# Earlier prefetch of the first weight chunks, later loads of cached values, head tables and states, and one semaphore per gated-activation load

A Trainium2 kernel in raw Bass, reviewed for correctness before it was run.

## The reference

~~~python
import math
import jax
import jax.numpy as jnp
from jax import lax
import numpy as np
D_MODEL = 2048
BATCH = 1
SEQ = 512
DEPTH = 2
DEC_BATCH = 8
DEC_SEQ = 8
PAST_LEN = 2048
PAGE_SIZE = 128
N_MIXERS = 2
NORM_EPS = 1e-6
DA_HEAD_DIM = 128
DA_V_DIM = 2 * DA_HEAD_DIM
DA_HEADS = D_MODEL // DA_V_DIM
DA_QK_WIDTH = DA_HEADS * 2 * DA_HEAD_DIM
DA_WIDTH = DA_HEADS * DA_V_DIM
DA_LAYER_INDEX = 1
LAMBDA_INIT = 0.8 - 0.6 * math.exp(-0.3 * (DA_LAYER_INDEX - 1))
Q_BLOCK = 128
RET_HEADS = 8
RET_K_DIM = D_MODEL // RET_HEADS
RET_V_DIM = 2 * RET_K_DIM
RET_QK_WIDTH = RET_HEADS * RET_K_DIM
RET_WIDTH = RET_HEADS * RET_V_DIM
RET_CHUNK = 128
ROPE_BASE = 10000.0
kernel_name = 'hybrid_diffattn_retention_step'
def rms_norm(x, w):
    xf = x.astype(jnp.float32)
    y = xf * lax.rsqrt(jnp.mean(xf * xf, axis=-1, keepdims=True) + NORM_EPS)
    return (y * w.astype(jnp.float32)).astype(x.dtype)
def head_rms_norm(x):
    return x * lax.rsqrt(jnp.mean(x * x, axis=-1, keepdims=True) + NORM_EPS)
def alibi_slopes():
    return jnp.exp2(-8.0 * jnp.arange(1, DA_HEADS + 1, dtype=jnp.float32) / DA_HEADS)
def retention_log_decay():
    return jnp.log1p(-jnp.exp2(-5.0 - jnp.arange(RET_HEADS, dtype=jnp.float32)))
def rotate(x, pos):
    half = x.shape[-1] // 2
    inv_freq = 1.0 / (ROPE_BASE ** jnp.linspace(0.0, 1.0, half, dtype=jnp.float32))
    ang = pos.astype(jnp.float32)[:, None] * inv_freq[None, :]
    cos = jnp.cos(ang)[None, :, None, :]
    sin = jnp.sin(ang)[None, :, None, :]
    xf = x.astype(jnp.float32)
    x1, x2 = xf[..., :half], xf[..., half:]
    return jnp.concatenate([x1 * cos - x2 * sin, x1 * sin + x2 * cos], axis=-1)
def diff_lambda(lq1, lk1, lq2, lk2):
    f = jnp.float32
    return (jnp.exp(jnp.sum(lq1.astype(f) * lk1.astype(f)))
            - jnp.exp(jnp.sum(lq2.astype(f) * lk2.astype(f))) + LAMBDA_INIT)
def diff_attn_project(h, w_in):
    b, s, _ = h.shape
    proj = h @ w_in
    q = proj[..., :DA_QK_WIDTH].reshape(b, s, DA_HEADS, 2, DA_HEAD_DIM)
    k = proj[..., DA_QK_WIDTH:2 * DA_QK_WIDTH].reshape(b, s, DA_HEADS, 2, DA_HEAD_DIM)
    v = proj[..., 2 * DA_QK_WIDTH:2 * DA_QK_WIDTH + DA_WIDTH].reshape(b, s, DA_HEADS, DA_V_DIM)
    g = proj[..., 2 * DA_QK_WIDTH + DA_WIDTH:]
    return q, k, v, g
def diff_attn_prompt(q, k, v, lam, slopes):
    b, s, nh, _, d = q.shape
    nb = s // Q_BLOCK
    scale = d ** -0.5
    qb = q.reshape(b, nb, Q_BLOCK, nh, 2, d).transpose(1, 0, 2, 3, 4, 5)
    pos_k = jnp.arange(s, dtype=jnp.int32)
    def block(args):
        q_blk, blk = args
        pos_q = blk * Q_BLOCK + jnp.arange(Q_BLOCK, dtype=jnp.int32)
        dist = (pos_q[:, None] - pos_k[None, :]).astype(jnp.float32)
        sc = jnp.einsum('bqhcd,bkhcd->bchqk', q_blk, k).astype(jnp.float32) * scale
        sc = sc - slopes[:, None, None] * dist[None]
        sc = jnp.where(dist >= 0, sc, -jnp.inf)
        p = jax.nn.softmax(sc, axis=-1)
        p = p[:, 0] - lam * p[:, 1]
        return jnp.einsum('bhqk,bkhe->bqhe', p.astype(v.dtype), v)
    o = lax.map(block, (qb, jnp.arange(nb, dtype=jnp.int32)))
    return o.transpose(1, 0, 2, 3, 4).reshape(b, s, nh, -1)
def diff_attn_sample(q, k_new, v_new, cache_k, cache_v, page_table, lam, slopes):
    db, t, nh, _, d = q.shape
    past = page_table.shape[1] * cache_k.shape[1]
    scale = d ** -0.5
    kp = cache_k[page_table].reshape(db, past, nh, 2, d)
    vp = cache_v[page_table].reshape(db, past, nh, -1)
    pos_q = past + jnp.arange(t, dtype=jnp.int32)
    pos_k = jnp.arange(past + t, dtype=jnp.int32)
    dist = (pos_q[:, None] - pos_k[None, :]).astype(jnp.float32)
    s_past = jnp.einsum('bqhcd,bkhcd->bchqk', q, kp)
    s_new = jnp.einsum('bqhcd,bkhcd->bchqk', q, k_new)
    sc = jnp.concatenate([s_past, s_new], axis=-1).astype(jnp.float32) * scale
    sc = sc - slopes[:, None, None] * dist[None]
    sc = jnp.where(dist >= 0, sc, -jnp.inf)
    p = jax.nn.softmax(sc, axis=-1)
    p = (p[:, 0] - lam * p[:, 1]).astype(v_new.dtype)
    return (jnp.einsum('bhqk,bkhe->bqhe', p[..., :past], vp)
            + jnp.einsum('bhqk,bkhe->bqhe', p[..., past:], v_new))
def diff_attn_output(o, g, subln_w, w_out):
    b, s = o.shape[:2]
    of = head_rms_norm(o.astype(jnp.float32)) * subln_w.astype(jnp.float32) * (1.0 - LAMBDA_INIT)
    gated = of.reshape(b, s, DA_WIDTH).astype(g.dtype) * jax.nn.silu(g)
    return gated @ w_out
def ret_project(h, w_in, pos):
    b, s, _ = h.shape
    proj = h @ w_in
    q = rotate(proj[..., :RET_QK_WIDTH].reshape(b, s, RET_HEADS, RET_K_DIM), pos)
    k = rotate(proj[..., RET_QK_WIDTH:2 * RET_QK_WIDTH].reshape(b, s, RET_HEADS, RET_K_DIM), pos) * (RET_K_DIM ** -0.5)
    v = proj[..., 2 * RET_QK_WIDTH:2 * RET_QK_WIDTH + RET_WIDTH].reshape(b, s, RET_HEADS, RET_V_DIM).astype(jnp.float32)
    g = proj[..., 2 * RET_QK_WIDTH + RET_WIDTH:]
    return q.transpose(0, 2, 1, 3), k.transpose(0, 2, 1, 3), v.transpose(0, 2, 1, 3), g
def retention_chunk(s_prev, q, k, v, log_g):
    c = q.shape[2]
    idx = jnp.arange(c, dtype=jnp.float32)
    diff = idx[:, None] - idx[None, :]
    decay = jnp.where(diff >= 0, jnp.exp(log_g[:, None, None] * jnp.maximum(diff, 0.0)), 0.0)
    scores = jnp.einsum('bhid,bhjd->bhij', q, k) * decay
    o = (jnp.einsum('bhij,bhje->bhie', scores, v)
         + jnp.einsum('bhid,bhde->bhie', q, s_prev) * jnp.exp(log_g[:, None] * (idx + 1.0))[:, :, None])
    k_dec = k * jnp.exp(log_g[:, None] * (c - 1.0 - idx))[:, :, None]
    s_new = jnp.exp(log_g * c)[:, None, None] * s_prev + jnp.einsum('bhjd,bhje->bhde', k_dec, v)
    return s_new, o
def retention_prompt(q, k, v, log_g):
    b, nh, s, dk = q.shape
    dv = v.shape[-1]
    nc = s // RET_CHUNK
    def chunks(t):
        return t.reshape(b, nh, nc, RET_CHUNK, t.shape[-1]).transpose(2, 0, 1, 3, 4)
    def step(state, xs):
        qc, kc, vc = xs
        return retention_chunk(state, qc, kc, vc, log_g)
    s0 = jnp.zeros((b, nh, dk, dv), jnp.float32)
    s_fin, oc = lax.scan(step, s0, (chunks(q), chunks(k), chunks(v)))
    o = oc.transpose(1, 2, 0, 3, 4).reshape(b, nh, s, dv)
    return o, s_fin
def ret_output(o, g, w_out):
    b, _, s, _ = o.shape
    on = head_rms_norm(o).transpose(0, 2, 1, 3).reshape(b, s, RET_WIDTH)
    return (on.astype(g.dtype) * jax.nn.silu(g)) @ w_out
def setup_inputs(seed: int = 0) -> dict:
    key = jax.random.key(seed)
    ks = jax.random.split(key, 20)
    f = jnp.float32
    n_pages = PAST_LEN // PAGE_SIZE
    n_used = DEC_BATCH * n_pages
    n_phys = n_used + (n_used + 3) // 4
    in_attn = 2 * DA_QK_WIDTH + 2 * DA_WIDTH
    in_ret = 2 * RET_QK_WIDTH + 2 * RET_WIDTH
    def gain(k, n):
        return 1.0 + 0.05 * jax.random.normal(k, (n,), f)
    page_table = jax.random.permutation(ks[5], n_phys)[:n_used].reshape(DEC_BATCH, n_pages).astype(jnp.int32)
    return {
        'x_prompt': jax.random.normal(ks[0], (BATCH, SEQ, D_MODEL), f),
        'x_sample': jax.random.normal(ks[1], (DEC_BATCH, DEC_SEQ, D_MODEL), f),
        'cache_k': jax.random.normal(ks[2], (n_phys, PAGE_SIZE, DA_HEADS, 2 * DA_HEAD_DIM), f),
        'cache_v': jax.random.normal(ks[3], (n_phys, PAGE_SIZE, DA_HEADS, DA_V_DIM), f),
        'page_table': page_table,
        'state_ret': 0.5 * jax.random.normal(ks[4], (DEC_BATCH, RET_HEADS, RET_K_DIM, RET_V_DIM), f),
        'norm_pre_attn': gain(ks[6], D_MODEL),
        'w_in_attn': jax.random.normal(ks[7], (D_MODEL, in_attn), f) * D_MODEL ** -0.5,
        'lambda_q1': 0.1 * jax.random.normal(ks[8], (DA_HEAD_DIM,), f),
        'lambda_k1': 0.1 * jax.random.normal(ks[9], (DA_HEAD_DIM,), f),
        'lambda_q2': 0.1 * jax.random.normal(ks[10], (DA_HEAD_DIM,), f),
        'lambda_k2': 0.1 * jax.random.normal(ks[11], (DA_HEAD_DIM,), f),
        'subln_w_attn': gain(ks[12], DA_V_DIM),
        'w_out_attn': jax.random.normal(ks[13], (DA_WIDTH, D_MODEL), f) * DA_WIDTH ** -0.5,
        'norm_post_attn': gain(ks[14], D_MODEL),
        'norm_pre_ret': gain(ks[15], D_MODEL),
        'w_in_ret': jax.random.normal(ks[16], (D_MODEL, in_ret), f) * D_MODEL ** -0.5,
        'w_out_ret': jax.random.normal(ks[17], (RET_WIDTH, D_MODEL), f) * RET_WIDTH ** -0.5,
        'norm_post_ret': gain(ks[18], D_MODEL),
    }
def reference(x_prompt, x_sample, cache_k, cache_v, page_table, state_ret,
              norm_pre_attn, w_in_attn, lambda_q1, lambda_k1, lambda_q2, lambda_k2,
              subln_w_attn, w_out_attn, norm_post_attn,
              norm_pre_ret, w_in_ret, w_out_ret, norm_post_ret):
    slopes = alibi_slopes()
    lam = diff_lambda(lambda_q1, lambda_k1, lambda_q2, lambda_k2)
    log_g = retention_log_decay()
    pos_prompt = jnp.arange(SEQ, dtype=jnp.int32)
    pos_sample = PAST_LEN + jnp.arange(DEC_SEQ, dtype=jnp.int32)
    y_prompt, y_sample = x_prompt, x_sample
    for layer in range(DEPTH):
        if layer % N_MIXERS == 0:
            hp = rms_norm(y_prompt, norm_pre_attn)
            hs = rms_norm(y_sample, norm_pre_attn)
            qp, kp, vp, gp = diff_attn_project(hp, w_in_attn)
            qs, ks_, vs, gs = diff_attn_project(hs, w_in_attn)
            op = diff_attn_prompt(qp, kp, vp, lam, slopes)
            osm = diff_attn_sample(qs, ks_, vs, cache_k, cache_v, page_table, lam, slopes)
            y_prompt = y_prompt + rms_norm(diff_attn_output(op, gp, subln_w_attn, w_out_attn), norm_post_attn)
            y_sample = y_sample + rms_norm(diff_attn_output(osm, gs, subln_w_attn, w_out_attn), norm_post_attn)
            k_prompt = kp.reshape(kp.shape[0], kp.shape[1], DA_HEADS, 2 * DA_HEAD_DIM)
            v_prompt = vp
            k_sample = ks_.reshape(ks_.shape[0], ks_.shape[1], DA_HEADS, 2 * DA_HEAD_DIM)
            v_sample = vs
        else:
            hp = rms_norm(y_prompt, norm_pre_ret)
            hs = rms_norm(y_sample, norm_pre_ret)
            qp, kp, vp, gp = ret_project(hp, w_in_ret, pos_prompt)
            qs, ks_, vs, gs = ret_project(hs, w_in_ret, pos_sample)
            op, sp = retention_prompt(qp, kp, vp, log_g)
            ss, osm = retention_chunk(state_ret.astype(jnp.float32), qs, ks_, vs, log_g)
            y_prompt = y_prompt + rms_norm(ret_output(op, gp, w_out_ret), norm_post_ret)
            y_sample = y_sample + rms_norm(ret_output(osm, gs, w_out_ret), norm_post_ret)
            ret_state_prompt = sp.astype(state_ret.dtype)
            ret_state_sample = ss.astype(state_ret.dtype)
    return (y_prompt, y_sample, k_prompt, v_prompt, ret_state_prompt, k_sample, v_sample, ret_state_sample)
_drawn_inputs = setup_inputs
def setup_inputs(seed=0):
    import zlib
    import numpy as np
    out = dict(_drawn_inputs(seed))
    spreads = {}
    factors = {}
    for name, (base, spread) in spreads.items():
        noise = np.random.default_rng([zlib.crc32(name.encode()), seed]).standard_normal(out[name].shape)
        drawn = base * np.exp(spread * noise) if base else spread * noise
        out[name] = jnp.asarray(drawn.astype(out[name].dtype))
    for name, factor in factors.items():
        out[name] = (out[name] * factor).astype(out[name].dtype)
    return out
~~~

## The kernel before

This version passed the check below.

Parts that the change does not touch are left out, as marked.

~~~python
import concourse.bass as bass
from concourse import mybir
from contextlib import ExitStack
import math
import numpy as np
D = 2048
SEQ = 512
NB, NQ = 8, 8
SMP = NB * NQ
T = SEQ + SMP
HALF = T // 2
PAST, PAGE = 2048, 128
PAGES = PAST // PAGE
HEADS = 8
EPS = 1e-6
LAMBDA_INIT = 0.8 - 0.6 * math.exp(-0.3 * 0)
SCALE = 128 ** -0.5
KT = D // 128
CH = 4
NCH = KT // CH
TILES = [(t, min(128, T - 128 * t)) for t in range(5)]
MASKED = -1e30
HC = 128 + 128 + 64 + 64 + 8 + 1 + 2
RING = {"k": 4, "v": 8}
GROUP = 4
NPAIR = 1 + PAGES // GROUP + 1
def shape_tables():
# ... lines 28 to 33 left out
    pick = (head[:, None] == np.arange(2)[None]).repeat(NQ, 1) * np.tile(tok[:, None] == np.arange(NQ)[None], (1, 2))
    rows = np.concatenate([dist_past, pick * (half == 0)[:, None], pick * (half == 1)[:, None]], 1)
    row = np.arange(SMP)
    pairs = []
    for g in range(HEADS // 2):
        sl = slope[2 * g + head][:, None]
        ahead = sl * GROUP * PAGE * np.arange(PAGES // GROUP)[None]
        dn = tok[:, None, None] - (row % NQ)[None, None]
        own = (row // NQ)[None, None] == np.arange(NB)[None, :, None]
        new = np.where(own & (dn >= 0), -sl[:, :, None] * dn, MASKED)
        pairs.append(np.concatenate([-sl, ahead, 0 * sl, new.reshape(32, NB * SMP)], 1))
    bias_pairs = np.stack(pairs)
    f = np.float32
    inv = (f(1.0) / (f(10000.0) ** np.linspace(0.0, 1.0, 128, dtype=f))).astype(f)
    where = np.concatenate([np.arange(SEQ), PAST + np.tile(np.arange(NQ), NB)]).astype(f)
# ... lines 49 to 52 left out
    for h in range(HEADS):
# ... lines 54 to 56 left out
        dec = np.where(diff >= 0, np.exp(lg * np.maximum(diff, 0)), 0) * w
        t = row % NQ
        ds = t[None] - t[:, None]
        decs = np.where((ds >= 0) & (row[None] // NQ == row[:, None] // NQ), np.exp(lg * np.maximum(ds, 0)), 0) * w
        pad = lambda a: np.concatenate([a, np.zeros((128 - a.shape[0], a.shape[1]))])
        spread = lambda a: np.broadcast_to(a[None], (128, a.size))
        kz = np.where(row[:, None] // NQ == np.arange(NB)[None], np.exp(lg * (NQ - 1.0 - t))[:, None], 0) * w
        heads.append(np.concatenate([dec, spread(np.exp(lg * (i + 1))), spread(np.exp(lg * (t + 1.0))), pad(decs), pad(kz),
                                     (np.exp(lg * (127.0 - i)) * w)[:, None],
                                     spread(np.exp(lg * np.array([128.0, 8.0])))], 1))
    eye = np.concatenate([np.eye(128), np.ones((128, 128))], 1)
    return [np.ascontiguousarray(a, dtype=f) for a in (bias_prompt, rows, bias_pairs, rope, np.stack(heads), eye)]
class Stage:
    def __init__(self, kind, /, **a):
        self.kind, self.a, self.upto = kind, a, {}
def adds(s):
    k, a = s.kind, s.a
    if k in ("relay_area", "load_rope", "row_tables"):
        return {}
    if k == "load_w":
        return {f"w_in{a['slot']}": 16}
    if k == "load_g":
        return {"gated_in": 16}
    if k == "split_w" or k == "split_g":
        return {"w_hi": 1, "w_lo": 1}
    if k == "project":
        i = a["i"]
        return {**({"w_used": 1} if i % 8 == 7 else {}), **({"proj0_full": 1} if i == 27 else {})}
    if k == "evacuate":
        return {f"proj{a['cb']}_drained": 1}
    if k == "rope":
        return {"rotated": 1}
    if k == "y_tile":
        return {f"x_in{a['t'] % 2}": 16, "y_full": 1, "y_sq": 1, "y_var": 1, "y_rstd": 1, "y_used": 1, "x_sum": 1}
    if k == "x_tile":
        return {**({} if a["stage"] else {f"x_in{a['t'] % 2}": 16}),
                "x_sq": 1, "x_var": 1, "x_rstd": 1, "x_normed": 1, "xt_full": 1, "x_hi": 4, "x_lo": 1}
    if k == "store_x":
        return {f"x_out{a['t'] % 2}": 16}
    table = {
        "load_bias_prompt": {"bias_prompt_in": 16}, "load_bias_sample": {"bias_sample_in": 16},
        "load_head": {"head_in": 16},
        "scores": {"full4": 1, "full5": 1, "drained4": 1, "drained5": 1, "max_ready": 1, "exp_ready": 1, "p_ready": 1},
        "p_transpose": {"full7": 1, "drained7": 1},
# ... lines 101 to 124 left out
    if k in table:
        return table[k]
    if k in ("load_k", "load_v"):
        return {f"{k[-1]}_in{a['p'] % RING[k[-1]]}": 16}
    if k == "load_state":
        return {f"state_in{a['b'] % 3}": 16}
    if k == "store_state":
        return {f"state_out{a['b'] % 2}": 16}
    if k == "page":
        n = 4 + a["p"] % 2
        return {f"full{n}": 1, f"drained{n}": 1}
    if k == "gate":
        n = 4 + a["t"] % 2
        return {f"full{n}": 1, f"drained{n}": 1}
    if k == "store_ret":
        return {"gt_out%d" % (a["t"] % 2): 16}
    raise KeyError(k)
class Segment:
    def __init__(self, stages, times=1, first=0):
        self.stages, self.times, self.first = stages, times, first
def project_step(out, i0, w, cols, coef, kinds, inserts, n0, last, krow=0):
    for i in range(32):
        n = n0 * NCH + i // 8
        if i % 8 == 0 and n == 0:
            for m in (0, 1):
                out.append(Stage("load_w", slot=m, **i0(m)))
            out.append(Stage("split_w", slot=0))
            out.append(Stage("load_w", slot=0, **i0(2)))
        for s in inserts.get(i, []):
            out.append(s)
        out.append(Stage("project", i=i))
        if i % 8 == 2 and not (last and i // 8 == NCH - 1):
            out.append(Stage("split_w", slot=(n + 1) % 2))
            if i0(n + 3) is not None:
                out.append(Stage("load_w", slot=(n + 1) % 2, **i0(n + 3)))
        if i == 28:
            out.append(Stage("evacuate", cb=0, **kinds))
    for s in inserts.get(32, []):
        out.append(s)
    out.append(Stage("evacuate", cb=1, **kinds))
def prompt_stages(hp, qb):
    return {0: [Stage("scores", hp=hp, qb=qb)], 12: [Stage("p_transpose", hp=hp, qb=qb)], 14: [Stage("pv", hp=hp, qb=qb)],
            28: [Stage("o_transpose", hp=hp, qb=qb)], 30: [Stage("store_gated", hp=hp, qb=qb)]}
def sample_stages(b):
    at = {}
    def put(i, *s):
        at.setdefault(i, []).extend(s)
    def ahead(kind, p):
        p += RING[kind[-1]]
        if p < PAGES:
            return [Stage(kind, b=b, p=p)]
        return [Stage(kind, b=b + 1, p=p - PAGES)] if b + 1 < NB else []
    put(0, Stage("place_q", b=b))
    if b:
        put(1, Stage("mix", b=b - 1))
    for p in range(PAGES):
        if p and p % GROUP == 0:
            put(2 + p, Stage("qk", b=b, group=p // GROUP - 1))
        put(2 + p, Stage("page", b=b, p=p), *ahead("load_k", p))
    put(18, Stage("qk", b=b, group=PAGES // GROUP - 1), Stage("soft_new", b=b), Stage("soft_exp", b=b))
    put(24, Stage("e_transpose", b=b))
    for p in range(PAGES):
        put(25 + p * 7 // PAGES, Stage("value", b=b, p=p), *ahead("load_v", p))
    put(32, Stage("value_new", b=b))
    if b == NB - 1:
        put(32, Stage("mix", b=b))
    return at
def merge(*ds):
    out = {}
    for d in ds:
        for i, s in d.items():
            out.setdefault(i, []).extend(s)
    return out
def attention_pair(first, project, last=False):
    out = []
    if not first:
        out.append(Stage("load_bias_sample"))
        for p in range(RING["k"]):
            out += [Stage("load_k", b=0, p=p)]
        for p in range(RING["v"]):
            out += [Stage("load_v", b=0, p=p)]
    def chunk(n):
        if n >= 8 * NCH:
            return None
        s, c = divmod(n, NCH)
        return dict(w="in0", row=c * CH, cols=(s % 4) * D + (s // 4) * 256, coef=512)
    for s in range(8):
        hh, kind = divmod(s, 4)
        ins = {}
        if not (first and s < 4) and not (last and s >= 4):
            hp = (hh + 1) % 2
            if kind == 0:
                out.append(Stage("load_bias_prompt", head=hh - 1))
            ins = prompt_stages(hp, kind)
            for i in ins:
                for x in ins[i]:
                    x.a["back"] = hh - 1
        if not first:
            ins = merge(ins, sample_stages(s))
        if project and kind >= 2:
            what = "kv"[kind - 2]
            ins = merge(ins, {3 + 3 * j: [Stage("natural", what=what, hh=hh, j=j)] for j in range(3)},
                        {13: [Stage("store_natural", what=what, hh=hh)]})
        if project:
            project_step(out, chunk, "in0", 0, 0, dict(kind="qkvg"[kind], hh=hh), ins, s, s == 7)
        else:
            for i in range(33):
                out += ins.get(i, [])
    if not first:
        out += [Stage("sample_end"), Stage("store_sample")]
    if project:
        out.append(Stage("carry"))
    return out
def outer_projection(w, krow, add):
    out = []
    for k in range(0, KT, CH):
        out.append(Stage("load_g", layer=w, row=krow + k, kt=k))
    def chunk(n):
        if n >= 8 * NCH:
            return None
        s, c = divmod(n, NCH)
        return dict(w=w, row=krow + c * CH, cols=s * 256, coef=0)
    for s in range(8):
        project_step(out, chunk, w, 0, 0, dict(kind="+" if add else "y", hh=s),
                     {8 * n: [Stage("split_g", kt=n * CH + k) for k in range(CH)] for n in range(NCH)} if s == 0 else {}, s, s == 7)
    return out
def retention_head():
    out = [Stage("load_head")] + [Stage("load_state", b=b) for b in range(3)]
    cols = [(0, 256), (D, 256), (2 * D, 512), (2 * D + 256, 512), (4 * D, 512), (4 * D + 256, 512)]
    cols[4], cols[5] = (2 * D + 2 * D, 512), (2 * D + 2 * D + 256, 512)
    def chunk(n):
        if n >= 6 * NCH:
            return None
        s, c = divmod(n, NCH)
        return dict(w="in1", row=c * CH, cols=cols[s][0], coef=cols[s][1])
    for s in range(6):
        ins = {}
        if s in (3, 4):
            ins = merge(ins, {2 + 2 * j: [Stage("natural", what="r", hh=s - 3, j=j)] for j in range(3)})
        if s == 4:
            for c in range(4):
                ins = merge(ins, {8 + 6 * c: [Stage("ret_scores", c=c)], 11 + 6 * c: [Stage("ret_out", c=c)],
                                  12 + 6 * c: [Stage("ret_state", c=c)], 13 + 6 * c: [Stage("ret_norm", t=c)]})
        if s == 5:
            ins = merge(ins, {0: [Stage("store_state_p"), Stage("rs_scores")], 7: [Stage("rs_intra")]})
            for b in range(NB):
                ins = merge(ins, {8 + 5 * b // 2: [Stage("rs_state", b=b)],
                                  10 + 5 * b // 2: [Stage("store_state", b=b)] + ([Stage("load_state", b=b + 3)] if b + 3 < NB else [])})
            ins = merge(ins, {28: [Stage("rs_out")], 29: [Stage("ret_norm", t=4)]})
        project_step(out, chunk, "in1", 0, 0, dict(kind=["q", "k", "v", "v", "g", "g"][s] + "r", hh=s % 2), ins, s, s == 5)
        if s < 2:
            out.append(Stage("rope", which=s))
    for t in range(5):
        out.append(Stage("gate", t=t))
        out.append(Stage("store_ret", t=t))
    return out
def norm_segment(stage):
    out = []
    for t in range(6):
        if stage and t < 5:
            out.append(Stage("y_tile", t=t, stage=stage))
        if stage and t:
            out.append(Stage("store_x", t=t - 1, stage=stage))
        if stage < 2 and t:
            out.append(Stage("x_tile", t=t - 1, stage=stage))
    return out
def plan():
    def relaid(stages):
        return Segment([Stage("relay_area")] + stages)
    segs = [Segment(norm_segment(0)),
            relaid([Stage("row_tables")] + attention_pair(True, True)),
            Segment(attention_pair(False, True), times=3, first=1),
            Segment(attention_pair(False, False, last=True), first=4),
            relaid(outer_projection("out0", 0, False)),
            Segment(norm_segment(1)),
            relaid([Stage("load_rope")]),
            Segment(retention_head(), times=8),
            relaid(outer_projection("out1", 0, False)),
            Segment(outer_projection("out1", KT, True)),
            Segment(norm_segment(2))]
    names = {}
    for seg in segs:
        total = {}
        for s in seg.stages:
            for name, n in adds(s).items():
                total[name] = total.get(name, 0) + n
                names[name] = n
            s.upto = dict(total)
        seg.total = total
    return segs, sorted(names)
def hybrid_step_kernel(nc, x_prompt, x_sample, cache_k, cache_v, page_table, state_ret, norm_pre_attn, w_in_attn,
                       lambda_q1, lambda_k1, lambda_q2, lambda_k2, subln_w_attn, w_out_attn, norm_post_attn,
                       norm_pre_ret, w_in_ret, w_out_ret, norm_post_ret,
                       y_prompt, y_sample, k_prompt, v_prompt, ret_state_prompt, k_sample, v_sample, ret_state_sample):
    f32, f32r, i32 = mybir.dt.float32, mybir.dt.float32r, mybir.dt.int32
    ALU, ACT, AX = mybir.AluOpType, mybir.ActivationFunctionType, mybir.AxisListType
    MUL, ADD, SUB, MAX = ALU.mult, ALU.add, ALU.subtract, ALU.max
# ... lines 322 to 325 left out
    gated0_d = nc.dram_tensor("gated_attention", (D, T), f32, kind="Internal").ap()
    gated1_d = nc.dram_tensor("gated_retention", (2 * D, T), f32, kind="Internal").ap()
    x1_d = nc.dram_tensor("x_between_layers", (T, D), f32, kind="Internal").ap()
    weights = {"in0": w_in_attn, "in1": w_in_ret, "out0": w_out_attn, "out1": w_out_ret}
    weights = {k: v.rearrange("(k p) n -> p k n", p=128) for k, v in weights.items()}
    gated = {"out0": gated0_d.rearrange("(k p) t -> p k t", p=128), "out1": gated1_d.rearrange("(k p) t -> p k t", p=128)}
    ck = cache_k.rearrange("n s h d -> n s (h d)")
    cv = cache_v.rearrange("n s h d -> n s (h d)")
# ... lines 334 to 342 left out
    with ctx:
        def sb(name, shape, dt=f32):
            return ctx.enter_context(nc.sbuf_tensor(name, shape, dt))
        XH, XL = sb("XH", [128, KT, T], f32r), sb("XL", [128, KT, T], f32r)
        WR = sb("WR", [128, 2, CH, 256])
        WH, WL = sb("WH", [128, 2, CH, 256], f32r), sb("WL", [128, 2, CH, 256], f32r)
        eye = sb("eye_sb", [128, 256])
        pt = sb("pt", [1, NB * PAGES], i32)
        wpre = sb("wpre", [128, 2, KT])
        subln = sb("subln", [128, 2])
        lam_neg = sb("lam_neg", [128, 1])
# ... lines 354 to 356 left out
        AREA = 27900
        area = sb("area", [128, AREA])
        used = [0]
        def lay(name, shape, dt=f32):
# ... lines 361 to 364 left out
            a = area[0:shape[0], lo:lo + n]
            if dt is not f32:
                a = a.bitcast(dt)
            if len(shape) == 3:
# ... lines 369 to 390 left out
        pst = lay("pst", [128, 8])
        Kr, Vr = lay("Kr", [128, RING["k"], 512]), lay("Vr", [128, RING["v"], 512])
        used[0] = 0
        rope, hc = lay("rope_sb", [128, 2 * T]), lay("hc", [128, HC])
# ... lines 395 to 407 left out
        low, high = [ctx.enter_context(nc.psum_tensor(n, [128, 4, 512], f32)) for n in ("low_banks", "high_banks")]
        bank = [(low, high)[i // 4][:, i % 4, :] for i in range(8)]
        sem = {n: ctx.enter_context(nc.semaphore(n)) for n in sem_names}
        const_in = ctx.enter_context(nc.semaphore("const_in"))
        page_table_in = ctx.enter_context(nc.semaphore("page_table_in"))
        wpost_in, wpost_free = ctx.enter_context(nc.semaphore("wpost_in")), ctx.enter_context(nc.semaphore("wpost_free"))
        rows_in = ctx.enter_context(nc.semaphore("rows_in"))
        rope_in = ctx.enter_context(nc.semaphore("rope_in"))
        setup_done = ctx.enter_context(nc.semaphore("setup_done"))
        lam_exp = ctx.enter_context(nc.semaphore("lam_exp"))
        lam_dot = ctx.enter_context(nc.semaphore("lam_dot"))
        starts_done = ctx.enter_context(nc.semaphore("starts_done"))
        sp_passed = ctx.enter_context(nc.semaphore("sp_passed"))
        pe_passed = ctx.enter_context(nc.semaphore("pe_passed"))
        chain_sem = {e: ctx.enter_context(nc.semaphore(f"{e}_order")) for e in ("dve", "act", "pool")}
        def start_of(name):
            return 16 if name.endswith("_out") or "_out" in name else 1
        DMA_NAMES = {n for n in sem_names if "_in" in n or "_out" in n}
        START = {n: (16 if n in DMA_NAMES else 1) for n in sem_names}
        class Count:
# ... lines 428 to 436 left out
            def done(self, name):
                v = self.start[name] + self.stage.upto.get(name, 0)
                if name in self.seg.total and self.seg.times > 1:
                    v = self.i * self.seg.total[name] + v
                return v
            def before(self, name):
                return self.done(name) - self.own.get(name, 0)
        class Order:
            ROOM = 512
# ... lines 446 to 456 left out
            def link(self, ins):
                self.n += 1
                ins.then_inc(self.sem, 1)
                v = self.start + self.n
                if self.seg is not None and self.seg.times > 1:
                    v = self.i * self.ROOM + v
                self.eng.wait_ge(self.sem, v)
        def run(eng, cnt, order, do):
            for seg in segs:
                def body(i):
                    cnt.enter(seg, i)
                    if order:
                        order.enter(seg, i)
                    for s in seg.stages:
                        f = do.get(s.kind)
                        if f:
                            cnt.at(s)
                            f(i + seg.first if seg.times > 1 else seg.first, **s.a)
                    if order:
                        order.leave()
# ... lines 477 to 493 left out
        PE_NAMES = [n for n in sem_names if n.startswith("full") or n in
                    ("w_used", "proj0_full", "y_full", "xt_full", "pv_done")]
        SP_NAMES = [n for n in sem_names if "_in" in n]
        ACT_NAMES = [n for n in sem_names if "_out" in n] + ["w_hi", "exp_ready", "e_rows", "y_sq", "x_sq", "x_normed", "x_hi",
                                                            "proj0_drained", "proj1_drained"]
        POOL_NAMES = ["o_rstd", "s_rstd", "y_rstd", "x_rstd"]
        DVE_NAMES = [n for n in sem_names if n not in PE_NAMES + SP_NAMES + ACT_NAMES + POOL_NAMES]
        block = ctx.enter_context(nc.Block())
        @block.sync
        def _(sp):
# ... lines 504 to 513 left out
            for n, v in enumerate((lambda_q1, lambda_k1, lambda_q2, lambda_k2)):
                sp.dma_start(njunk[:, n * 128:(n + 1) * 128], v.partition_broadcast(128)).then_inc(const_in, 16)
            sp.wait_ge(page_table_in, 16)
            def stand_apart():
                if c.seg.times > 1:
                    sp.sem_inc(sp_passed, 1)
            def load_w(g, slot, w, row, cols, coef):
                sp.wait_ge(sem["w_lo"], c.before("w_lo"))
                stand_apart()
                col = bass.ds(g * coef + cols, 256) if coef else slice(cols, cols + 256)
                sp.dma_start(WR[:, slot, :, :], weights[w][:, row:row + CH, col]).then_inc(sem[f"w_in{slot}"], 16)
            def load_g(g, layer, row, kt):
                for n in ("gated_out", "gs_out") if layer == "out0" else ("gt_out0", "gt_out1"):
                    sp.wait_ge(sem[n], c.before(n))
                sp.wait_ge(sem["w_lo"], c.before("w_lo"))
                sp.dma_start(gstage[:, kt:kt + CH, :], gated[layer][:, row:row + CH, :]).then_inc(sem["gated_in"], 16)
            def load_cache(src, ring, name, freed):
                def f(g, b, p):
                    sp.wait_ge(sem[freed(p)], c.before(freed(p)))
                    stand_apart()
                    page = sp.value_load(pt[0:1, b * PAGES + p:b * PAGES + p + 1], min_val=0, max_val=src.shape[0] - 1)
                    sp.dma_start(ring[:, p % RING[name], :],
                                 src[bass.ds(page, 1), :, bass.ds((g - 1) * 512, 512)].rearrange("a s n -> s (a n)")
                                 ).then_inc(sem[f"{name}_in{p % RING[name]}"], 16)
                return f
            def load_bias_sample(g):
                sp.wait_ge(sem["drained7"], c.before("drained7"))
                sp.wait_ge(sem["drained6"], c.before("drained6"))
                stand_apart()
                sp.dma_start(pair_row[:], bias_pairs_d[bass.ds(g - 1, 1), :, :].rearrange("a p n -> p (a n)")
                             ).then_inc(sem["bias_sample_in"], 16)
            def row_tables(g):
                sp.dma_start(dist_past[:], rows_d[:, 0:GROUP * PAGE]).then_inc(rows_in, 16)
                sp.dma_start(picks[:], rows_d[:, GROUP * PAGE:GROUP * PAGE + 32]).then_inc(rows_in, 16)
            def load_bias_prompt(g, head):
                sp.wait_ge(sem["drained5"], c.before("drained5"))
                stand_apart()
                sp.dma_start(bH[:], bias_prompt_d[bass.ds(g * 2 + head, 1), :, :].rearrange("a p n -> p (a n)")
                             ).then_inc(sem["bias_prompt_in"], 16)
            def load_head(g):
                if True:
                    sp.wait_ge(sem["drained4"], c.before("drained4"))
                    sp.wait_ge(sem["drained5"], c.before("drained5"))
# ... lines 557 to 559 left out
                sp.dma_start(hc[:], heads_d[bass.ds(g, 1), :, :].rearrange("a p n -> p (a n)")).then_inc(sem["head_in"], 16)
            def load_rope(g):
                sp.dma_start(rope[:], rope_d).then_inc(rope_in, 16)
            def load_state(g, b):
                for n in ("full6", "drained4", "drained5", "full5"):
                    sp.wait_ge(sem[n], c.before(n))
# ... lines 566 to 569 left out
            def load_x(t, src):
                R = TILES[t][1]
                sp.dma_start(xt[0:R, t % 2, :], src if src is not None else (xp[t * 128:t * 128 + R, :] if t < 4 else xs)
                             ).then_inc(sem[f"x_in{t % 2}"], 16)
            def y_tile(g, t, stage):
                R = TILES[t][1]
# ... lines 576 to 582 left out
            def x_tile(g, t, stage):
                if not stage:
                    if t > 1:
                        sp.wait_ge(sem["x_normed"], c.before("x_normed") - 1)
                    load_x(t, None)
            run(sp, c, None, dict(relay_area=all_done(sp, c), load_w=load_w, load_g=load_g, load_k=load_cache(ck, Kr, "k", lambda p: f"full{4 + p % 2}"),
                                  load_v=load_cache(cv, Vr, "v", lambda p: "pv_done"), load_bias_sample=load_bias_sample,
                                  load_bias_prompt=load_bias_prompt, load_head=load_head, load_state=load_state,
                                  y_tile=y_tile, x_tile=x_tile, load_rope=load_rope, row_tables=row_tables))
        @block.tensor
        def _(pe):
# ... lines 594 to 598 left out
            pe.wait_ge(setup_done, 2)
            def mm(out, a, b, start=True, stop=True):
                return nc.tensor.matmul(out, a, b, start=start, stop=stop, skip_group_check=True)
            def tr(out, a, n=128):
                return nc.tensor.matmul(out, a, ident[0:n, 0:n], start=True, stop=True, is_transpose=True, skip_group_check=True)
            def project(g, i):
                chunk, cb, k = i // 8, (i // 4) % 2, i % 4
                slot, kt = chunk % 2, chunk * CH + k
                if i % 8 == 0:
                    pe.wait_ge(sem["w_lo"], c.before("w_lo"))
# ... lines 609 to 613 left out
                for n, (a, x) in enumerate(((WH, XH), (WH, XL), (WL, XH))):
                    for half in range(2):
                        last = mm(bank[2 * cb + half][:, 0:HALF], a[:, slot, k, w], x[:, kt, half * HALF:(half + 1) * HALF],
                                  start=kt == 0 and n == 0, stop=kt == KT - 1 and n == 2)
                if i == 27:
                    last.then_inc(sem["proj0_full"], 1)
# ... lines 620 to 660 left out
            def page(g, b, p):
                n = 4 + p % 2
                pe.wait_ge(sem[f"k_in{p % RING['k']}"], c.before(f"k_in{p % RING['k']}"))
                pe.wait_ge(sem[f"drained{n}"], c.before(f"drained{n}"))
                for j in range(4):
# ... lines 666 to 689 left out
            def value(g, b, p):
                if p == 0:
                    pe.wait_ge(sem["drained4"], c.before("drained4"))
                    pe.wait_ge(sem["drained6"], c.before("drained6"))
                pe.wait_ge(sem[f"v_in{p % RING['v']}"], c.before(f"v_in{p % RING['v']}"))
                mm(bank[6][0:32, :], e_all[:, p, :], Vr[:, p % RING["v"], :], start=p == 0, stop=False).then_inc(sem["pv_done"], 1)
            def value_new(g, b):
                pe.wait_ge(sem["drained5"], c.before("drained5"))
                pe.sem_inc(pe_passed, 1)
                mm(bank[6][0:32, :], e_new[:], vS[0:SMP, :], start=False).then_inc(sem["full6"], 1)
            def mix(g, b):
                pe.wait_ge(sem["drained6"], c.before("drained6"))
# ... lines 702 to 722 left out
            def ret_out(g, c_):
                for n in ("drained4", "qd_ready", "drained6", "drained7"):
                    pe.wait_ge(sem[n], c.before(n))
                mm(bank[6][:, :], sT[:], rvn[:, c_, :], start=True, stop=c_ == 0)
                if c_ == 0:
                    pe.wait_ge(sem["drained5"], c.before("drained5"))
                last = None
                if c_:
                    for e in range(2):
                        last = mm(bank[6][:, :], qd[:, e, :], Sp[:, e, :], start=False, stop=e == 1)
                    last.then_inc(sem["full6"], 1)
            def ret_out0(g, c_):
# ... lines 735 to 754 left out
            def rs_intra(g):
                for n in ("drained4", "drained5", "drained6", "qd_ready"):
                    pe.wait_ge(sem[n], c.before(n))
                pe.sem_inc(pe_passed, 1)
                mm(bank[6][0:SMP, :], sT[0:SMP, 0:SMP], rvn[0:SMP, 4, :], start=True, stop=False)
            def rs_state(g, b):
                pe.wait_ge(sem[f"state_in{b % 3}"], c.before(f"state_in{b % 3}"))
                pe.sem_inc(pe_passed, 1)
                for e in range(2):
                    mm(bank[6][0:SMP, :], qz[:, e, b * SMP:(b + 1) * SMP], Sin[:, b % 3, e * 512:(e + 1) * 512],
                       start=False, stop=b == NB - 1 and e == 1)
                for e in range(2):
                    pe.wait_ge(sem[f"drained{4 + e}"], c.before(f"drained{4 + e}"))
# ... lines 768 to 780 left out
            def y_tile(g, t, stage):
                R = TILES[t][1]
                for n in ("proj0_drained", "proj1_drained", "y_used"):
                    pe.wait_ge(sem[n], c.before(n))
                for j in range(KT):
                    last = tr(bank[j // 4][0:R, (j % 4) * 128:(j % 4) * 128 + 128], yT[:, j, t * 128:t * 128 + R])
                last.then_inc(sem["y_full"], 1)
            def x_tile(g, t, stage):
                R = TILES[t][1]
                pe.wait_ge(sem["x_normed"], c.done("x_normed"))
                pe.wait_ge(sem["x_lo"], c.before("x_lo"))
                for j in range(KT):
                    last = tr(bank[4 + j // 4][:, (j % 4) * 128:(j % 4) * 128 + R], yn[0:R, t % 2, j * 128:(j + 1) * 128], R)
                last.then_inc(sem["xt_full"], 1)
            run(pe, c, None, dict(project=project, scores=scores, p_transpose=p_transpose, pv=pv, o_transpose=o_transpose,
                                  natural=natural, page=page, qk=qk, soft_new=soft_new, e_transpose=e_transpose, mix=mix, value=value, value_new=value_new, sample_end=sample_end,
                                  ret_scores=lambda g, c: ret_scores(g, c),
# ... lines 798 to 801 left out
        def _(act):
            c, o = Count(), Order(act, "act")
            def copy(out, in_, scale=1.0):
                return nc.scalar.activation(out, in_, ACT.Copy, scale=scale)
            begin(act, ACT_NAMES)
            act.nop().then_inc(starts_done, 1)
            act.wait_ge(starts_done, 5)
            act.wait_ge(lam_dot, 1)
            nc.scalar.activation(small[:, 2:4], small[:, 0:2], ACT.Exp).then_inc(lam_exp, 1)
            def split_w(g, slot):
                act.wait_ge(sem[f"w_in{slot}"], c.before(f"w_in{slot}"))
                act.wait_ge(sem["w_used"], c.before("w_used"))
                copy(WH[:, slot, :, :], WR[:, slot, :, :]).then_inc(sem["w_hi"], 1)
                act.wait_ge(sem["w_hi"], c.done("w_hi"))
            def split_g(g, kt):
                act.wait_ge(sem["gated_in"], c.before("gated_in"))
                act.wait_ge(sem["w_used"], c.before("w_used"))
                copy(XH[:, kt, :], gstage[:, kt, :]).then_inc(sem["w_hi"], 1)
                act.wait_ge(sem["w_hi"], c.done("w_hi"))
            def evacuate(g, cb, kind, hh):
                full = "w_used" if cb else "proj0_full"
                act.wait_ge(sem[full], c.before(full))
                if kind == "+":
                    return
                f, extra = ACT.Copy, None
                if kind == "g":
                    act.wait_ge(sem["drained7"], c.before("drained7"))
                    act.wait_ge(sem["carried"], c.before("carried"))
                    dst, f, extra = sg[:, cb, :], ACT.Silu, sgN[:, hh * 2 + cb, :]
                elif kind == "gr":
                    for n in ("drained4", "drained5"):
# ... lines 833 to 854 left out
                last = nc.scalar.activation(dst[:, HALF:T], bank[2 * cb + 1][:, 0:HALF], f)
                if extra is not None:
                    o.link(last)
                    last = copy(extra, dst[:, SEQ:T])
# ... lines 859 to 897 left out
            def store_gated(g, hp, qb, back):
                act.wait_ge(sem["drained7"], c.before("drained7"))
                row = g * 512 + back * 256
                act.dma_start(gated0_d[bass.ds(row, 256), qb * 128:(qb + 1) * 128].rearrange("(e p) t -> p e t", p=128), gP[:]
                              ).then_inc(sem["gated_out"], 16)
            def page(g, b, p):
# ... lines 904 to 957 left out
            def y_tile(g, t, stage):
                R = TILES[t][1]
# ... lines 960 to 963 left out
            def x_tile(g, t, stage):
                R = TILES[t][1]
# ... lines 966 to 982 left out
            def store_x(g, t, stage):
                R = TILES[t][1]
# ... lines 985 to 997 left out
        def _(dve):
# ... lines 999 to 1017 left out
            o.start = o.n
            def row_tables(g):
                dve.wait_ge(rows_in, 32)
                o.link(v.scalar_tensor_tensor(out=pick_lam[:], in0=picks[:, 16:32], scalar=lam_neg[0:32, :], in1=picks[:, 0:16],
                                              op0=MUL, op1=ADD))
                o.link(v.memset(qrow[:], 0.0))
            def split_w(g, slot):
                dve.wait_ge(sem["w_hi"], c.done("w_hi"))
                v.tensor_tensor(WL[:, slot, :, :], WR[:, slot, :, :], WH[:, slot, :, :].bitcast(f32), SUB).then_inc(sem["w_lo"], 1)
                dve.wait_ge(sem["w_lo"], c.done("w_lo"))
            def split_g(g, kt):
                dve.wait_ge(sem["w_hi"], c.done("w_hi"))
                v.tensor_tensor(XL[:, kt, :], gstage[:, kt, :], XH[:, kt, :].bitcast(f32), SUB).then_inc(sem["w_lo"], 1)
                dve.wait_ge(sem["w_lo"], c.done("w_lo"))
            def evacuate(g, cb, kind, hh):
# ... lines 1033 to 1153 left out
            def carry(g):
# ... lines 1155 to 1161 left out
                dve.wait_ge(sem["carried"], c.done("carried"))
            def load_rope(g):
                o.link(v.memset(qz[:], 0.0))
            def rope_(g, which):
# ... lines 1166 to 1205 left out
            def ret_norm(g, t):
                R = TILES[t][1]
# ... lines 1208 to 1250 left out
            def y_tile(g, t, stage):
                R = TILES[t][1]
# ... lines 1253 to 1263 left out
            def x_tile(g, t, stage):
                R = TILES[t][1]
# ... lines 1266 to 1281 left out
        def _(pool):
# ... lines 1283 to 1296 left out
            def ret_norm(g, t):
                R = TILES[t][1]
                pool.wait_ge(sem["o_var"], c.done("o_var"))
                rsqrt(rst[0:R, 1:2], rst[0:R, 0:1], "o_rstd", R)
            def y_tile(g, t, stage):
                R = TILES[t][1]
                pool.wait_ge(sem["y_var"], c.done("y_var"))
                rsqrt(nst[0:R, t % 2, 1:2], nst[0:R, t % 2, 0:1], "y_rstd", R)
            def x_tile(g, t, stage):
                R = TILES[t][1]
# ... lines 1307 to 1309 left out
_INS = ["x_prompt", "x_sample", "cache_k", "cache_v", "page_table", "state_ret", "norm_pre_attn", "w_in_attn",
        "lambda_q1", "lambda_k1", "lambda_q2", "lambda_k2", "subln_w_attn", "w_out_attn", "norm_post_attn",
        "norm_pre_ret", "w_in_ret", "w_out_ret", "norm_post_ret"]
_OUTS = [(1, SEQ, D), (NB, NQ, D), (1, SEQ, HEADS, 256), (1, SEQ, HEADS, 256), (1, HEADS, 256, 512),
         (NB, NQ, HEADS, 256), (NB, NQ, HEADS, 256), (NB, HEADS, 256, 512)]
def kernel(**inputs):
# ... lines 1316 to 1321 left out
    for name in _INS:
        a = _np.ascontiguousarray(inputs[name])
        arrays[f"in_{name}"] = a
        args.append(nc.dram_tensor(f"in_{name}", a.shape, _mybir.dt.from_np(a.dtype), kind="ExternalInput").ap())
    for i, shape in enumerate(_OUTS):
        args.append(nc.dram_tensor(f"out_{i}", shape, _mybir.dt.float32, kind="ExternalOutput").ap())
# ... lines 1328 to 1331 left out
~~~

## The change

Each segment that loads weights now issues its first three weight loads and its first weight split ahead of its other stages, except that in the attention loop four `load_k` stand between the second weight load and the split. In the segments that re-lay the shared area, they go ahead of `relay_area`, because `WR`, `WH` and `WL` lie outside that area and need not wait for it to empty. Loads that are needed later (the first eight value pages, the head tables, the first three retention states) move into the projection's step sequence, so they no longer delay the weights. The gated activations get one semaphore per group of four k-tiles, so `split_g` can start on the first group while the others are still arriving.

~~~diff
--- before.py
+++ after.py
@@ -75,9 +75,9 @@
         return {}
     if k == "load_w":
         return {f"w_in{a['slot']}": 16}
     if k == "load_g":
-        return {"gated_in": 16}
+        return {f"gated_in{a['kt'] // CH}": 16}
     if k == "split_w" or k == "split_g":
         return {"w_hi": 1, "w_lo": 1}
     if k == "project":
         i = a["i"]
@@ -141,16 +141,14 @@
     raise KeyError(k)
 class Segment:
     def __init__(self, stages, times=1, first=0):
         self.stages, self.times, self.first = stages, times, first
+def first_weights(chunk, between=()):
+    return ([Stage("load_w", slot=m, **chunk(m)) for m in (0, 1)] + list(between)
+            + [Stage("split_w", slot=0), Stage("load_w", slot=0, **chunk(2))])
 def project_step(out, i0, w, cols, coef, kinds, inserts, n0, last, krow=0):
     for i in range(32):
         n = n0 * NCH + i // 8
-        if i % 8 == 0 and n == 0:
-            for m in (0, 1):
-                out.append(Stage("load_w", slot=m, **i0(m)))
-            out.append(Stage("split_w", slot=0))
-            out.append(Stage("load_w", slot=0, **i0(2)))
         for s in inserts.get(i, []):
             out.append(s)
         out.append(Stage("project", i=i))
         if i % 8 == 2 and not (last and i // 8 == NCH - 1):
@@ -174,8 +172,11 @@
         if p < PAGES:
             return [Stage(kind, b=b, p=p)]
         return [Stage(kind, b=b + 1, p=p - PAGES)] if b + 1 < NB else []
     put(0, Stage("place_q", b=b))
+    if b == 0:
+        for p in range(RING["v"]):
+            put(4 + p, Stage("load_v", b=0, p=p))
     if b:
         put(1, Stage("mix", b=b - 1))
     for p in range(PAGES):
         if p and p % GROUP == 0:
@@ -195,20 +196,19 @@
         for i, s in d.items():
             out.setdefault(i, []).extend(s)
     return out
 def attention_pair(first, project, last=False):
-    out = []
-    if not first:
-        out.append(Stage("load_bias_sample"))
-        for p in range(RING["k"]):
-            out += [Stage("load_k", b=0, p=p)]
-        for p in range(RING["v"]):
-            out += [Stage("load_v", b=0, p=p)]
     def chunk(n):
         if n >= 8 * NCH:
             return None
         s, c = divmod(n, NCH)
         return dict(w="in0", row=c * CH, cols=(s % 4) * D + (s // 4) * 256, coef=512)
+    keys = [] if first else [Stage("load_k", b=0, p=p) for p in range(RING["k"])]
+    out = first_weights(chunk, keys) if project else keys
+    if first:
+        out += [Stage("relay_area"), Stage("row_tables")]
+    else:
+        out.append(Stage("load_bias_sample"))
     for s in range(8):
         hh, kind = divmod(s, 4)
         ins = {}
         if not (first and s < 4) and not (last and s >= 4):
@@ -235,31 +235,31 @@
     if project:
         out.append(Stage("carry"))
     return out
 def outer_projection(w, krow, add):
-    out = []
-    for k in range(0, KT, CH):
-        out.append(Stage("load_g", layer=w, row=krow + k, kt=k))
     def chunk(n):
         if n >= 8 * NCH:
             return None
         s, c = divmod(n, NCH)
         return dict(w=w, row=krow + c * CH, cols=s * 256, coef=0)
+    out = first_weights(chunk) + ([] if add else [Stage("relay_area")])
+    for k in range(0, KT, CH):
+        out.append(Stage("load_g", layer=w, row=krow + k, kt=k))
     for s in range(8):
         project_step(out, chunk, w, 0, 0, dict(kind="+" if add else "y", hh=s),
                      {8 * n: [Stage("split_g", kt=n * CH + k) for k in range(CH)] for n in range(NCH)} if s == 0 else {}, s, s == 7)
     return out
 def retention_head():
-    out = [Stage("load_head")] + [Stage("load_state", b=b) for b in range(3)]
     cols = [(0, 256), (D, 256), (2 * D, 512), (2 * D + 256, 512), (4 * D, 512), (4 * D + 256, 512)]
     cols[4], cols[5] = (2 * D + 2 * D, 512), (2 * D + 2 * D + 256, 512)
     def chunk(n):
         if n >= 6 * NCH:
             return None
         s, c = divmod(n, NCH)
         return dict(w="in1", row=c * CH, cols=cols[s][0], coef=cols[s][1])
+    out = first_weights(chunk)
     for s in range(6):
-        ins = {}
+        ins = {8: [Stage("load_head")] + [Stage("load_state", b=b) for b in range(3)]} if s == 0 else {}
         if s in (3, 4):
             ins = merge(ins, {2 + 2 * j: [Stage("natural", what="r", hh=s - 3, j=j)] for j in range(3)})
         if s == 4:
             for c in range(4):
@@ -288,19 +288,17 @@
         if stage < 2 and t:
             out.append(Stage("x_tile", t=t - 1, stage=stage))
     return out
 def plan():
-    def relaid(stages):
-        return Segment([Stage("relay_area")] + stages)
     segs = [Segment(norm_segment(0)),
-            relaid([Stage("row_tables")] + attention_pair(True, True)),
+            Segment(attention_pair(True, True)),
             Segment(attention_pair(False, True), times=3, first=1),
             Segment(attention_pair(False, False, last=True), first=4),
-            relaid(outer_projection("out0", 0, False)),
+            Segment(outer_projection("out0", 0, False)),
             Segment(norm_segment(1)),
-            relaid([Stage("load_rope")]),
+            Segment([Stage("relay_area"), Stage("load_rope")]),
             Segment(retention_head(), times=8),
-            relaid(outer_projection("out1", 0, False)),
+            Segment(outer_projection("out1", 0, False)),
             Segment(outer_projection("out1", KT, True)),
             Segment(norm_segment(2))]
     names = {}
     for seg in segs:
@@ -525,9 +523,9 @@
             def load_g(g, layer, row, kt):
                 for n in ("gated_out", "gs_out") if layer == "out0" else ("gt_out0", "gt_out1"):
                     sp.wait_ge(sem[n], c.before(n))
                 sp.wait_ge(sem["w_lo"], c.before("w_lo"))
-                sp.dma_start(gstage[:, kt:kt + CH, :], gated[layer][:, row:row + CH, :]).then_inc(sem["gated_in"], 16)
+                sp.dma_start(gstage[:, kt:kt + CH, :], gated[layer][:, row:row + CH, :]).then_inc(sem[f"gated_in{kt // CH}"], 16)
             def load_cache(src, ring, name, freed):
                 def f(g, b, p):
                     sp.wait_ge(sem[freed(p)], c.before(freed(p)))
                     stand_apart()
@@ -813,9 +811,9 @@
                 act.wait_ge(sem["w_used"], c.before("w_used"))
                 copy(WH[:, slot, :, :], WR[:, slot, :, :]).then_inc(sem["w_hi"], 1)
                 act.wait_ge(sem["w_hi"], c.done("w_hi"))
             def split_g(g, kt):
-                act.wait_ge(sem["gated_in"], c.before("gated_in"))
+                act.wait_ge(sem[f"gated_in{kt // CH}"], c.before(f"gated_in{kt // CH}"))
                 act.wait_ge(sem["w_used"], c.before("w_used"))
                 copy(XH[:, kt, :], gstage[:, kt, :]).then_inc(sem["w_hi"], 1)
                 act.wait_ge(sem["w_hi"], c.done("w_hi"))
             def evacuate(g, cb, kind, hh):
~~~

## The check

The check is the build for the chip, then a run in the instruction-level simulator with its race detector on. The run must end, and the outputs must be finite and agree with the reference within bounds. The ways it can end:

A. it passes
B. a data race: two accesses to the same memory (SBUF, PSUM or DRAM) that nothing orders, a PSUM bank conflict among them
C. a semaphore race: a wait that different increments can meet, or an increment or clear that is not ordered with a wait and can change what the wait sees
D. deadlock or hang: instructions wait on each other for ever, whether the build finds the cycle, the simulator stops, or the run times out
E. NaN or inf turns up in an output or on the way
F. wrong values: finite, but they differ from the reference by more than the check allows
G. a read of memory that was never written or still holds another tile's data, or an access out of bounds
H. the build refuses the kernel: no space, an operand or instruction that the hardware rules do not allow, or a check of the builder such as low-precision accumulation
I. the chip stops the program with an error

## The review, before the run

**Weight ring (WR, WH, WL).** SP writes `WR`. ACT and DVE read it in `split_w`.
- `load_w` still begins with `sp.wait_ge(sem["w_lo"], c.before("w_lo"))`, so every earlier split has finished reading.
- With s as the segment's starting count, `first_weights` gives: load slot 0 (w_in0 s+16), load slot 1 (w_in1 s+16), split 0 (w_lo s+1), load slot 0 again (w_in0 s+32).
- ACT's split waits for s+16. The second load waits for w_lo s+1. Two transfers never share `w_in0` in flight.
- `project_step` still continues with `i0(n + 3)`, which starts at chunk 3, so no chunk is lost or loaded twice.

**`relay_area` after the prefetch.** Its full wait now follows two loads, a split and a third load.
- None of these needs an action that comes after the relay on any engine. The split needs `w_in0` and the old `w_used`. The third load needs only that split. There is no cycle.
- If only SP held the relay wait, the question is who could write the area too early. ACT evacuates at `i == 28` after `proj0_full` (i = 27), which uses chunk 3.
- SP loads chunk 3 at i = 2, after its own relay, so every evacuation remains ordered behind it. `load_g`, `row_tables` and `load_rope` also stay after the relay.

**XH/XL in the first attention segment.** PE may start `project` before SP's relay completes.
- The first w_lo comes from DVE after its last x_tile, and XL needs the finished XH. That orders PE behind both.
- x_tile transposes use banks 4 to 7 and project uses banks 0 to 3.

**Attention loop.** Weights no longer wait behind `drained6`/`drained7`, so an ordering that had come for free could have vanished.
- The last segment runs the same sample stages and the first half of the score stages with no weight loads at all and passed before. Their own waits therefore likely suffice.
- Evacuation at s = 0 depends on chunk 3, which SP issues after `load_bias_sample`'s waits.

**Kr and Vr.**
- The first `load_k` calls wait for all of the previous trip's full4 or full5. Slots 0 to 3 were last read by pages 12 to 15, whose parity matches.
- `load_v` at steps 4 to 11 waits for the previous trip's `pv_done`. The first `value` is at step 25, and the next refill comes after it. Eight slots have eight semaphores.
- `sample_stages` also serves the non-projecting segment, so no value page goes missing there.

**Retention loop.** `load_head` and three `load_state` calls move to step 8 of s = 0.
- Before that step only load_w, split_w and project occur. These add none of the drained or full counts the two loads wait for, so the wait values are unchanged.
- No stage that reads `hc` or `Sin` precedes step 8.
- Evacuation and rope at s = 0 lose the implied order through `load_head`. PE order gives `proj0_full` after PE's old reads, and chunk 3's w_lo follows DVE's old reads, so the q buffer is free.

**gated_in0 to gated_in3.** Loads kt = 0, 4, 8 and 12 map to 0 to 3, and split_g uses the same `kt // CH`.
- Each gets one +16 per segment. The names contain `_in`, so the start value of 16 and the SP ownership follow.
- DVE reads `gstage` after `w_hi`. The concurrent load and split touch disjoint k-tiles.
- In the adding pass `load_g` waits w_lo s+1, which covers all of the previous pass's reads.

**Other checks.** Matmul flags, shapes and arithmetic are unchanged. Three more semaphores are few against the 256 that the Trainium skill's main page gives per NeuronCore, of which some are reserved.

**Least trust.** The weight loads ahead of the first segment's relay deserve the least trust. They are safe only if no scratch of the norm segment (`njunk`, for example) lies over `WR`, and that layout is not shown. `WR` is its own `sbuf_tensor` outside `area`, which speaks against an overlap.

Chances: A 0.85, B 0.06, C 0.02, D 0.03, E 0.005, F 0.015, G 0.01, H 0.01, I 0.00.

Forecast: A

## The result

The version passed the check.

## Which parts matter

Each of these was run through the same check:

- the change without its part at lines 148 to 178 (from `if i % 8 == 0 and n == 0:`) of the kernel before: failed with a data race ("RaceCondition: Single-core race (core 0) / WRITE(WR) without proper synchronization with prior op WRITE(WR) that updates w_in0 to 48, but this WRITE only waited on w_in0 >= 32. Both are SDMA packets (numbered per (queue, engine) ring, over the whole run, in the order their producers registered them): prior is packets on HWDGE queue of SP (qSPDynamicHW) engines 0,1,2,3,4,5,6,7,8,9,10,11,12,13,14,15 (#16 on engine 0); current is packets on HWDGE queue of SP (qSPDynamicHW) engines 0,1,2,3,4,5,6,7,8,9,10,11,12,13,14,15 (#19 on engine 0): same ring (engine 0)")

## Why

**Weight ring: one split between two loads of a slot.** `load_w` waits only for splits: `sp.wait_ge(sem["w_lo"], c.before("w_lo"))`. It has no direct wait for an earlier load of its own slot. Unless some other wait orders them, two loads into one slot are therefore ordered only if a split of that slot stands between them, because that split waits for the first load's count.

In the first segment that uses weights, `w_in0` starts at 16. `first_weights` loads slot 0 (32) and slot 1, splits slot 0 after `w_in0` reaches 32, then loads slot 0 again (48). After that, `project_step` alternates. At `i % 8 == 2` it splits `(n + 1) % 2` and loads chunk `n + 3` into the same slot. An attention or outer-projection trip has 3 + 29 = 32 loads and 1 + 31 = 32 splits, so the next trip starts balanced.

**The run with a part left out decides this point.** The removal in `project_step` was left out, while `first_weights` was, by the line range, still in place. The prologue then stood twice in the stage list. The extra slot-0 load followed the load that takes `w_in0` to 48, and no split lay between them. Its `w_lo` wait covered only the first split, which implies `w_in0 >= 32`. The message says exactly that: "updates w_in0 to 48, but this WRITE only waited on w_in0 >= 32". Both writes were on the same SP queue and ring, and that did not order them. The Trainium skill's page on DMA says the same: placing two transfers on one queue or engine does not replace a semaphore wait.

The left-out range also holds the new early `load_v` stages. The run stopped at the weight race, so it says nothing about them.

**`gated_in0` to `gated_in3`.** All four `load_g` stages stand before any `split_g` in the stage list. `kt` takes the values 0, 4, 8 and 12, so `kt // CH` gives a separate semaphore to each. `split_g` uses the same expression, and `adds` declares the same name. Each semaphore gains 16 per segment. A partial wait on one shared semaphore would have been a slip, since engine completions of later loads can fill an earlier load's count; the DMA page reports stale reads from this. That variant is not run.

**Early weights before `relay_area`.** `WR`, `WH` and `WL` are separate `sb(...)` tensors, outside `area`. In the segments with a relay, `load_g`, `row_tables` and `load_rope` stay behind it in SP order; of their targets, only the rope table's place in the area is printed. So does chunk 3, which the first evacuation needs through `proj0_full`. Moving an area load ahead of the relay would have lost that order (not run).

**K and V pages.** `load_k` still waits for `full4` or `full5`, and `load_v` for `pv_done`. The early V loads stand at steps 4 to 11, and the first `value` stands at step 25. They sit in `sample_stages`, which the non-projecting segment also uses.

**Head tables and states.** They move to step 8 of the first sweep. Only weight loads, splits and projections come before them in the trip, so the counts in their printed waits are the same as before; a few lines of both loads are not printed.

**What the evidence does not settle.** No run isolates the relay move, the K/V move, the head and state move or the four semaphores. The full version's pass covers them only together. Which engines other than SP act on `relay_area` cannot be read from the printed lines.

## On a chip

A simulator pass does not show when the now earlier and more concurrent transfers really land on a chip, nor whether the reordering saves time. The Trainium skill's DMA page says that transfers on one queue may finish their writes out of order, so the chip relies on the semaphore waits in the code; nothing shown is a chip run.

## The review in hindsight

The forecast was right. The deciding step was the count in the first section: load slot 0, load slot 1, split 0, load slot 0 again, ending in "Two transfers never share `w_in0` in flight." together with "no chunk is lost or loaded twice". The left-out run breaks those two statements and fails with a race on `WR`, so the review had found the property whose loss that run shows.

One real weakness is the place named for least trust. It feared that norm scratch might lie over `WR`, yet `WR = sb("WR", [128, 2, CH, 256])` is its own tensor, and the review says so itself. The pairing of loads with splits, now divided between `first_weights` and `project_step`, is the spot that the left-out run shows to be sensitive. The review had already counted that pairing and found it sound.

## What to carry to other kernels

When a prologue is moved out of a loop builder into a helper, check that the old copy is gone, and count loads against consumers per buffer slot. If a load waits only for the consumer, a second load of the same slot with no consumer between them races with the first unless some other wait orders the two, even on the same DMA queue. When work is to start on part of several transfers in flight, give each transfer its own semaphore and check that the producer, the waiter and the count table derive its name from the same expression.
